# A change to a kernel

A Trainium2 kernel in Tile. Each change is traced through the code before it is run; then its result is given, and at the end why.

## The inputs

From the reference program:

~~~python
D_MODEL = 1024
BATCH = 1
SEQ = 2048
DEPTH = 1
HEAD_DIM = 64
N_MIXERS = 4
GROUP_WIDTH = D_MODEL // N_MIXERS
N_GROUP_HEADS = GROUP_WIDTH // HEAD_DIM
MIX_WIDTH = N_MIXERS * GROUP_WIDTH
N_IN_SLICES = 13
IN_WIDTH = N_IN_SLICES * GROUP_WIDTH
DILATED_PAIRS = ((128, 1), (512, 4), (2048, 16))
ATT_BLOCK = 128
SGU_CHUNK = 128
POOL_SIZES = (2, 4, 8, 16)
POOL_CH = GROUP_WIDTH // len(POOL_SIZES)
RET_CHUNK = 128
NORM_EPS = 1e-6
kernel_name = "hymba_hybrid_dilated_sgu_pool_retention"
_drawn_inputs = setup_inputs
def setup_inputs(seed: int = 0) -> dict:
    key = jax.random.key(seed)
    ks = jax.random.split(key, 12)
    f32 = jnp.float32
    nrm = lambda k, shape: jax.random.normal(k, shape, f32)
    return {
        "x": nrm(ks[0], (BATCH, SEQ, D_MODEL)),
        "pre_g": 1.0 + 0.05 * nrm(ks[1], (DEPTH, D_MODEL)),
        "w_in": nrm(ks[2], (DEPTH, D_MODEL, IN_WIDTH)) * D_MODEL ** -0.5,
        "sgu_g": 1.0 + 0.05 * nrm(ks[3], (DEPTH, GROUP_WIDTH)),
        "sgu_w": nrm(ks[4], (DEPTH, N_GROUP_HEADS, SGU_CHUNK, SGU_CHUNK)) * SGU_CHUNK ** -0.5,
        "sgu_b": 1.0 + 0.05 * nrm(ks[5], (DEPTH, N_GROUP_HEADS, SGU_CHUNK)),
        "pool_w": nrm(ks[6], (DEPTH, len(POOL_SIZES), POOL_CH, POOL_CH)) * POOL_CH ** -0.5,
        "pool_scale": 1.0 + 0.1 * nrm(ks[7], (DEPTH, GROUP_WIDTH)),
        "ret_g": 1.0 + 0.05 * nrm(ks[8], (DEPTH, GROUP_WIDTH)),
        "w_out": nrm(ks[9], (DEPTH, MIX_WIDTH, D_MODEL)) * MIX_WIDTH ** -0.5,
        "post_g": 1.0 + 0.05 * nrm(ks[10], (DEPTH, D_MODEL)),
    }
def setup_inputs(seed=0):
    import zlib
    import numpy as np
    out = dict(_drawn_inputs(seed))
    spreads = {}
    factors = {}
    for name, (base, spread) in spreads.items():
        noise = np.random.default_rng([zlib.crc32(name.encode()), seed]).standard_normal(out[name].shape)
        drawn = base * np.exp(spread * noise) if base else spread * noise
        out[name] = __import__('jax').numpy.asarray(drawn.astype(out[name].dtype))
    for name, factor in factors.items():
        out[name] = (out[name] * factor).astype(out[name].dtype)
    return out
~~~

## The kernel

This version passes the check below.

~~~python
from contextlib import ExitStack
import numpy as np
import concourse.bass as bass
import concourse.tile as tile
from concourse import mybir
from concourse._compat import with_exitstack
F32 = mybir.dt.float32
F32R = mybir.dt.float32r
I32 = mybir.dt.int32
AF = mybir.ActivationFunctionType
ALU = mybir.AluOpType
PSUM = bass.MemoryType.PSUM
DRAM = bass.MemoryType.DRAM
P = 128
SEQ = 2048
DM = 1024
KT = DM // P
GRP = 512
NG = SEQ // GRP
HALF = 1024
HD = 64
EPS = 1e-6
RSQRT_SEED = 0x5F3759DF
POOL_SIZES = (2, 4, 8, 16)
DILS = (1, 4, 16)
COL = {n: i * 256 for i, n in enumerate(
    ("aq", "ak", "av", "ag", "bu", "bv", "bg", "cx", "cg", "dq", "dk", "dv", "dg"))}
C_ID, C_DEC, C_ZETA, C_XI, C_CD, C_INVP, C_CNT, C_MIX = 0, 128, 640, 896, 1152, 1408, 1410, 1442
T_1, T_4, T_16, T_HEAD = 0, 256, 512, 640
MASKED = 1e30
def mix_constants():
    f = np.float32
    c = np.zeros((P, C_MIX), f)
    c[:, C_ID:C_ID + P] = np.eye(P, dtype=f)
    log_g = np.log(f(1.0) - np.exp2(f(-5.0) - np.arange(4, dtype=f))).astype(f)
    i = np.arange(P, dtype=f)
    diff = i[:, None] - i[None, :]
    scale = f(HD ** -0.5)
    for h in range(4):
        p, s = h // 2, h % 2
        dec = np.where(diff >= 0, np.exp(log_g[h] * np.maximum(diff, f(0.0))), f(0.0)).astype(f)
        o = C_DEC + (s * 2 + p) * P
        c[:, o:o + P] = dec.T * scale
        c[:, C_ZETA + h * HD:C_ZETA + (h + 1) * HD] = (np.exp(log_g[h] * (P - 1 - i)).astype(f) * scale)[:, None]
        rows = slice(s * HD, (s + 1) * HD)
        c[rows, C_XI + p * P:C_XI + (p + 1) * P] = np.exp(log_g[h] * (i + 1)).astype(f)[None, :]
        c[rows, C_CD + p * P:C_CD + (p + 1) * P] = np.exp(log_g[h] * f(P)).astype(f)
        c[rows, C_INVP + p] = f(1.0) / f(POOL_SIZES[h])
        t = np.arange(16)
        c[rows, C_CNT + p * 16:C_CNT + (p + 1) * 16] = f(1.0) / np.minimum(t + 1, POOL_SIZES[h]).astype(f)
    return c
def attention_tables():
    f = np.float32
    tab = np.zeros((P, 4, T_HEAD), f)
    pos = np.arange(P)
    p1 = 16 * (pos % 8) + pos // 8
    p4 = 4 * (pos % 32) + pos // 32
    k1 = np.concatenate([p1, P + p1])
    k4 = np.concatenate([np.concatenate([np.arange(32) * 4 + m, P + np.arange(32) * 4 + m]) for m in range(4)])
    slopes = np.exp2(f(-8.0) * (np.arange(4, dtype=f) + f(1.0)) / f(4.0)).astype(f)
    for h in range(4):
        for off, qi, ki, dil in ((T_1, p1, k1, 1), (T_4, p4, k4, 4), (T_16, pos, P + pos, 16)):
            dist = qi[:, None] + P - ki[None, :]
            band = (dist >= 0) & (dist <= P)
            tab[:, h, off:off + len(ki)] = np.where(band, -slopes[h] * f(HD ** 0.5) * (dist * dil).astype(f), f(-MASKED))
    return tab.reshape(P, 4 * T_HEAD)
@with_exitstack
def hymba(ctx: ExitStack, tc: tile.TileContext, x, pre_g, w_in, sgu_g, sgu_w, sgu_b, pool_w,
          pool_scale, ret_g, w_out, post_g, cmix, catt, out, dbg=None, npart=8):
    nc = tc.nc
    V, A, G, T, D = nc.vector, nc.scalar, nc.gpsimd, nc.tensor, nc.sync
    def r32(ap):
        return ap.bitcast(F32)
    def mm(o, lhsT, rhs, start, stop):
        T.matmul(o, lhsT, rhs, start=start, stop=stop, skip_group_check=True)
    def transpose(o, i, n=P):
        T.transpose(o, i, ident[:n, :n])
    cp = ctx.enter_context(tc.tile_pool(name="const", bufs=1))
    big = ctx.enter_context(tc.tile_pool(name="big", bufs=4))
    small = ctx.enter_context(tc.tile_pool(name="small", bufs=4))
    acc = ctx.enter_context(tc.tile_pool(name="acc", bufs=2, space=PSUM))
    dram = ctx.enter_context(tc.tile_pool(name="dram", bufs=1, space=DRAM))
    def scratch(name, shape):
        if dbg is not None and name in dbg:
            return dbg[name]
        return dram.tile(shape, F32, name=name)
    qk_d = [[scratch(f"qk{t}{e}", [2, P, SEQ]) for e in range(2)] for t in range(2)]
    v_d = scratch("vd", [4, SEQ, 2 * HD])
    ag_d = [scratch(f"agd{e}", [P, SEQ]) for e in range(2)]
    y_d = [[scratch(f"yd{g}_{e}", [P, 2, GRP]) for e in range(8)] for g in range(NG)]
    part_d = scratch("partd", [SEQ, DM])
    st_d = [scratch(f"std{p}", [2, 2, 3, SEQ]) for p in range(2)]
    f_d = [scratch(f"fd{p}", [2, 3, SEQ]) for p in range(2)]
    ident = cp.tile([P, P], F32, name="ident")
    def rsqrt(o, v, n):
        sh = small.tile([P, 16], I32, tag="rs_i", name="rs_i")[:, :n]
        V.tensor_scalar(sh, v.bitcast(I32), 1, None, ALU.arith_shift_right)
        yi = small.tile([P, 16], I32, tag="rs_y", name="rs_y")[:, :n]
        V.tensor_scalar(yi, sh, -1, RSQRT_SEED, ALU.mult, ALU.add)
        nh = small.tile([P, 16], F32, tag="rs_h", name="rs_h")[:, :n]
        V.tensor_scalar(nh, v, -0.5, None, ALU.mult)
        y = yi.bitcast(F32)
        for it in range(3):
            t = small.tile([P, 16], F32, tag="rs_t", name="rs_t")[:, :n]
            V.tensor_tensor(t, y, y, ALU.mult)
            V.tensor_tensor(t, t, nh, ALU.mult)
            y2 = o if it == 2 else small.tile([P, 16], F32, tag="rs_n", name="rs_n")[:, :n]
            V.scalar_tensor_tensor(y2, t, 1.5, y, ALU.add, ALU.mult)
            y = y2
    with ExitStack() as c1:
        k1 = c1.enter_context(tc.tile_pool(name="k1", bufs=1))
        p1 = c1.enter_context(tc.tile_pool(name="p1", bufs=1, reuse_waits="tile"))
        ps1 = c1.enter_context(tc.tile_pool(name="ps1", bufs=2, space=PSUM, reuse_waits="tile"))
        cm = k1.tile([P, C_MIX - P], F32, name="cm")
        pre_b = k1.tile([P, DM], F32, name="pre_b")
        D.dma_start(ident, cmix[:, :P])
        D.dma_start(pre_b, pre_g[0].partition_broadcast(P))
        dec = cm[:, C_DEC - P:C_ZETA - P].rearrange("j (s p i) -> j s p i", s=2, p=2)
        zeta = cm[:, C_ZETA - P:C_XI - P]
        xi = cm[:, C_XI - P:C_CD - P].rearrange("q (p i) -> q p i", p=2)
        cd = cm[:, C_CD - P:C_INVP - P].rearrange("q (p i) -> q p i", p=2)
        invp = cm[:, C_INVP - P:C_CNT - P]
        cnt = cm[:, C_CNT - P:C_MIX - P].rearrange("q (p t) -> q p t", p=2)
        wsT = k1.tile([P, 4, P], F32, name="wsT")
        b_bc = k1.tile([P, 2, P], F32, name="b_bc")
        ret_b = k1.tile([P, 256], F32, name="ret_b")
        pw = k1.tile([P, 2, P], F32, name="pw")
        cols = k1.tile([P, 2, 2], F32, name="cols")
        sg_col, sc_col = cols[:, 0], cols[:, 1]
        def load_tables():
            D.dma_start(cm, cmix[:, P:])
            D.dma_start(ret_b, ret_g[0].partition_broadcast(P))
            with nc.allow_non_contiguous_dma(reason="512 scalars"):
                D.dma_start(sg_col, sgu_g[0].rearrange("(e p) -> p e", p=P))
                D.dma_start(sc_col, pool_scale[0].rearrange("(e p) -> p e", p=P))
            G.memset(pw, 0.0)
            for h in range(4):
                p, s = h // 2, h % 2
                rows = slice(s * HD, (s + 1) * HD)
                D.dma_start(pw[rows, p, rows], pool_w[0, h])
                D.dma_start(b_bc[rows, p], sgu_b[0, h].partition_broadcast(HD))
            ws = p1.tile([P, 4, P], F32, tag="w2", bufs=W2, name="ws")
            D.dma_start(ws, sgu_w[0].rearrange("g t s -> t g s"))
            for h in range(4):
                pt = ps1.tile([P, 512], F32, tag="pt", bufs=2, name="ps_ws")
                transpose(pt[:, :P], ws[:, h])
                V.tensor_copy(wsT[:, h], pt[:, :P])
                G.affine_select(wsT[:, h], wsT[:, h], [[1, P]], ALU.is_ge, 0.0, base=0, channel_multiplier=-1)
        W2 = 6
        hT = {}
        def prologue(g, step):
            hh = big.tile([P, KT, GRP], F32R, tag="big", name=f"hh{g}")
            hl = big.tile([P, KT, GRP], F32R, tag="big", name=f"hl{g}")
            hT[g] = (hh, hl)
            for t0 in range(0, 4, step):
                xts, ss = [], small.tile([P, 16], F32, tag="ss", name="ss")[:, :step]
                for j in range(step):
                    xt = p1.tile([P, DM], F32, tag="xt", bufs=2, name="xt")
                    t = g * 4 + t0 + j
                    D.dma_start(xt, x[0, t * P:(t + 1) * P])
                    tt = slice((t0 + j) * P, (t0 + j + 1) * P)
                    A.activation(hl[:, :, tt], xt.rearrange("p (k d) -> p k d", k=KT), AF.Square,
                                 accum_out=ss[:, j:j + 1])
                    xts.append(xt)
                rstd = small.tile([P, 16], F32, tag="rstd", name="rstd")[:, :step]
                V.tensor_scalar(ss, ss, 1.0 / DM, EPS, ALU.mult, ALU.add)
                rsqrt(rstd, ss, step)
                for j in range(step):
                    xs = xts[j]
                    V.scalar_tensor_tensor(xs, xs, rstd[:, j:j + 1], pre_b, ALU.mult, ALU.mult)
                    tt = slice((t0 + j) * P, (t0 + j + 1) * P)
                    for kh in range(2):
                        pt = ps1.tile([P, 4, P], F32, tag="pt", bufs=2, name="ps_x")
                        for k in range(4):
                            transpose(pt[:, k], xs[:, (kh * 4 + k) * P:(kh * 4 + k + 1) * P])
                        ks = slice(kh * 4, kh * 4 + 4)
                        A.activation(hh[:, ks, tt], pt, AF.Copy)
                        V.tensor_tensor(hl[:, ks, tt], pt, r32(hh[:, ks, tt]), ALU.subtract)
        w_src = w_in[0].rearrange("(k p) e -> p k e", p=P)
        def weights(col, n):
            w = p1.tile([P, 2, KT, n], F32R, tag=f"w{n}", bufs=3 if n == P else 1, name=f"w{n}")
            kc = KT * P // n
            for k in range(0, KT, kc):
                raw = p1.tile([P, kc, n], F32, tag="raw", bufs=2, name="raw")
                D.dma_start(raw, w_src[:, k:k + kc, col:col + n])
                A.activation(w[:, 0, k:k + kc], raw, AF.Copy)
                V.tensor_tensor(w[:, 1, k:k + kc], raw, r32(w[:, 0, k:k + kc]), ALU.subtract)
            return w
        def proj_t(w, g):
            ps = acc.tile([P, GRP], F32, tag="acc", name="ps_t")
            hh, hl = hT[g]
            for k in range(KT):
                mm(ps, w[:, 0, k], hh[:, k], k == 0, False)
                mm(ps, w[:, 0, k], hl[:, k], False, False)
                mm(ps, w[:, 1, k], hh[:, k], False, k == KT - 1)
            return ps
        def proj_m(w, g, t2):
            ps = acc.tile([P, 2, 256], F32, tag="acc", name="ps_m")
            hh, hl = hT[g]
            for j in range(2):
                tt = slice((t2 * 2 + j) * P, (t2 * 2 + j + 1) * P)
                for k in range(KT):
                    mm(ps[:, j], hh[:, k, tt], w[:, 0, k], k == 0, False)
                    mm(ps[:, j], hh[:, k, tt], w[:, 1, k], False, False)
                    mm(ps[:, j], hl[:, k, tt], w[:, 0, k], False, k == KT - 1)
            return ps
        def w2(name, dt=F32):
            return p1.tile([P, GRP], dt, tag="w2", bufs=W2, name=name)
        def blocked(ap):
            return ap.rearrange("p (b i r) -> p b r i", b=4, r=16)
        def emit_y(y, e, g):
            ys = p1.tile([P, 2, GRP], F32R, tag="ys", bufs=2, name="ys")
            A.activation(ys[:, 0], y, AF.Copy)
            G.tensor_tensor(ys[:, 1], y, r32(ys[:, 0]), ALU.subtract)
            D.dma_start(y_d[g][e], r32(ys))
        def a_values(gs):
            w = weights(COL["av"], 256)
            for g in gs:
                for t2 in range(2):
                    ps = proj_m(w, g, t2).rearrange("p j (h d) -> p j h d", h=4)
                    vt = p1.tile([P, 2, 4, 2, HD], F32R, tag="ys", bufs=2, name="vt")
                    A.activation(vt[:, :, :, 0], ps, AF.Copy)
                    V.tensor_tensor(vt[:, :, :, 1], ps, r32(vt[:, :, :, 0]), ALU.subtract)
                    for j in range(2):
                        t = g * 4 + t2 * 2 + j
                        D.dma_start(v_d[:, t * P:(t + 1) * P].rearrange("h t d -> t h d"),
                                    r32(vt[:, j]).rearrange("p h l d -> p h (l d)"))
        def a_qk(which, e, gs):
            w = weights(COL["aq" if which == 0 else "ak"] + e * P, P)
            for g in gs:
                ps = blocked(proj_t(w, g))
                hi, lo = w2("qk_hi", F32R), w2("qk_lo", F32R)
                hi_b, lo_b = (z.rearrange("p (b r i) -> p b r i", b=4, r=16) for z in (hi, lo))
                A.activation(hi_b, ps, AF.Copy)
                V.tensor_tensor(lo_b, ps, r32(hi_b), ALU.subtract)
                D.dma_start(qk_d[which][e][0, :, g * GRP:(g + 1) * GRP], r32(hi))
                D.dma_start(qk_d[which][e][1, :, g * GRP:(g + 1) * GRP], r32(lo))
        def a_gate(e, gs):
            w = weights(COL["ag"] + e * P, P)
            for g in gs:
                sg = w2("ag_s")
                A.activation(sg.rearrange("p (b r i) -> p b r i", b=4, r=16), blocked(proj_t(w, g)), AF.Silu)
                D.dma_start(ag_d[e][:, g * GRP:(g + 1) * GRP], sg)
        def b_values(gs):
            w = weights(COL["bv"], 256)
            vn = p1.tile([P, 8, 256], F32, tag="hold", bufs=4, name="vn")
            mv = small.tile([P, 8, 2], F32, tag="lnmv", name="lnmv")
            for gi, g in enumerate(gs):
                for t2 in range(2):
                    ps = proj_m(w, g, t2)
                    c = gi * 4 + t2 * 2
                    A.activation(vn[:, c:c + 2], ps, AF.Copy)
                    for j in range(2):
                        st = small.tile([P, 6], F32, tag="lnst", name="lnst")
                        V.bn_stats(st, vn[:, c + j])
                        V.bn_aggr(mv[:, c + j], st)
            var = small.tile([P, 16], F32, tag="lnv", name="lnv")[:, :8]
            rstd = small.tile([P, 16], F32, tag="lnr", name="lnr")[:, :8]
            V.tensor_scalar(var, mv[:, :, 1], 1.0, EPS, ALU.mult, ALU.add)
            rsqrt(rstd, var, 8)
            for c in range(8):
                V.tensor_scalar(vn[:, c], vn[:, c], mv[:, c, 0:1], rstd[:, c:c + 1], ALU.subtract, ALU.mult)
            return vn
        def b_mix(vn, e, gs):
            wu = weights(COL["bu"] + e * P, P)
            t1s = []
            for gi, g in enumerate(gs):
                pm = ps1.tile([P, 4, P], F32, tag="br", bufs=4, name="ps_mix")
                for c in range(4):
                    for s in range(2):
                        h = 2 * e + s
                        mm(pm[s * HD:(s + 1) * HD, c], vn[:, gi * 4 + c, h * HD:(h + 1) * HD], wsT[:, h],
                           c == 0, c == 3)
                t1 = w2("b_t1")
                V.scalar_tensor_tensor(t1.rearrange("p (c t) -> p c t", c=4), pm, sg_col[:, e:e + 1],
                                       b_bc[:, e:e + 1].broadcast_to([P, 4, P]), ALU.mult, ALU.add)
                pu = proj_t(wu, g)
                V.tensor_tensor(t1, pu, t1, ALU.mult)
                t1s.append(t1)
            wg = weights(COL["bg"] + e * P, P)
            for g, t1 in zip(gs, t1s):
                sg = w2("b_sg")
                A.activation(sg, proj_t(wg, g), AF.Silu)
                G.tensor_tensor(t1, t1, sg, ALU.mult)
                emit_y(t1, 2 + e, g)
        halo = [None, None]
        def c_mix(e, gs):
            wx = weights(COL["cx"] + e * P, P)
            pcs = []
            for g in gs:
                xc = p1.tile([P, 16 + GRP], F32, tag="cx", bufs=1, name="c_x")
                if g == 0:
                    G.memset(xc[:, :16], 0.0)
                else:
                    G.tensor_copy(xc[:, :16], halo[e])
                A.activation(xc[:, 16:], proj_t(wx, g), AF.Copy)
                if g + 1 < NG:
                    halo[e] = small.tile([P, 16], F32, tag="halo", bufs=3, name="halo")
                    G.tensor_copy(halo[e], xc[:, GRP:])
                s_ = p1.tile([P, 16 + GRP], F32, tag="cs", bufs=2, name="c_s")
                G.tensor_tensor(s_[:, 1:], xc[:, 1:], xc[:, :-1], ALU.add)
                sums = s_
                lead, w_ = 1, 2
                top = 4 if e == 0 else 16
                while w_ < top:
                    n_ = p1.tile([P, 16 + GRP], F32, tag="cs", bufs=2, name="c_s")
                    lead += w_
                    last = 2 * w_ == top
                    rows = slice(HD, P) if last else slice(0, P)
                    G.tensor_tensor(n_[rows, lead:], sums[rows, lead:], sums[rows, lead - w_:-w_], ALU.add)
                    if last:
                        G.tensor_copy(n_[:HD, 16:], sums[:HD, 16:])
                    sums, w_ = n_, 2 * w_
                pl = w2("c_pl")
                V.scalar_tensor_tensor(pl, sums[:, 16:], invp[:, e:e + 1], xc[:, 16:], ALU.mult, ALU.subtract)
                if g == 0:
                    G.tensor_tensor(sums[:, 16:32], sums[:, 16:32], cnt[:, e], ALU.mult)
                    G.tensor_tensor(pl[:, :16], sums[:, 16:32], xc[:, 16:32], ALU.subtract)
                pc = ps1.tile([P, GRP], F32, tag="br", bufs=4, name="ps_c")
                mm(pc, pw[:, e], pl, True, True)
                pcs.append(pc)
            wg = weights(COL["cg"] + e * P, P)
            for g, pc in zip(gs, pcs):
                sg = w2("c_sg")
                A.activation(sg, proj_t(wg, g), AF.Silu)
                y = w2("c_y")
                V.scalar_tensor_tensor(y, pc, sc_col[:, e:e + 1], sg, ALU.mult, ALU.mult)
                emit_y(y, 4 + e, g)
        state = [None]
        def d_qk(which, gs, dst):
            for e in range(2):
                w = weights(COL["dq" if which == 0 else "dk"] + e * P, P)
                for gi, g in enumerate(gs):
                    ps = proj_t(w, g)
                    o = dst[:, e, gi * GRP:(gi + 1) * GRP]
                    if which == 0:
                        A.activation(o, ps, AF.Copy)
                    else:
                        V.tensor_copy(o, ps)
        def d_vg(which, gs, dst):
            w = weights(COL["dv" if which == 0 else "dg"], 256)
            for gi, g in enumerate(gs):
                for t2 in range(2):
                    ps = proj_m(w, g, t2)
                    o = dst[:, gi * 4 + t2 * 2:gi * 4 + t2 * 2 + 2]
                    A.activation(o, ps, AF.Copy if which == 0 else AF.Silu)
                    if which == 1:
                        G.tensor_tensor(o, o, ret_b.unsqueeze(1).broadcast_to([P, 2, 256]), ALU.mult)
        def d_chunks(gs, q, k, v, sg):
            for gi, g in enumerate(gs):
                of = p1.tile([P, 4, 4, HD], F32, tag="of", bufs=1, name="d_of")
                mv = small.tile([P, 16, 2], F32, tag="dmv", name="dmv")
                for c in range(4):
                    n = gi * 4 + c
                    tt = slice(n * P, (n + 1) * P)
                    if state[0] is None:
                        state[0] = p1.tile([P, 2, P], F32, tag="st", bufs=2, name="d_st")
                        G.memset(state[0], 0.0)
                    st = state[0]
                    qx = p1.tile([P, 2, P], F32, tag="qx", bufs=1, name="d_qx")
                    G.tensor_tensor(qx, q[:, :, tt], xi, ALU.mult)
                    it = w2("d_in").rearrange("j (s p i) -> j s p i", s=2, p=2)
                    for s in range(2):
                        pi = ps1.tile([P, 2, P], F32, tag="br", bufs=4, name="ps_in")
                        rows = slice(s * HD, (s + 1) * HD)
                        for p in range(2):
                            mm(pi[:, p], k[rows, p, tt], q[rows, p, tt], True, True)
                        V.tensor_tensor(it[:, s], pi, dec[:, s], ALU.mult)
                    pk = ps1.tile([P, 2, P], F32, tag="br", bufs=4, name="ps_k")
                    for p in range(2):
                        transpose(pk[:, p], k[:, p, tt])
                    kz = p1.tile([P, 256], F32, tag="kz", bufs=1, name="d_kz")
                    V.tensor_tensor(kz, pk.rearrange("j p d -> j (p d)"), zeta, ALU.mult)
                    po = ps1.tile([P, 256], F32, tag="br", bufs=4, name="ps_of")
                    for p in range(2):
                        mm(po[:, p * P:(p + 1) * P], qx[:, p], st[:, p], p == 0, False)
                    for h in range(4):
                        hs = slice(h * HD, (h + 1) * HD)
                        mm(po[:, hs], it[:, h % 2, h // 2], v[:, n, hs], False, h == 3)
                    A.activation(of[:, c], po.rearrange("i (h e) -> i h e", h=4), AF.Copy)
                    for h in range(4):
                        bs = small.tile([P, 6], F32, tag="dbs", name="dbs")
                        V.bn_stats(bs, of[:, c, h])
                        V.bn_aggr(mv[:, c * 4 + h], bs)
                    if g * 4 + c < 15:
                        pv = ps1.tile([P, 2, HD], F32, tag="br", bufs=4, name="ps_kv")
                        for h in range(4):
                            hs = slice(h * HD, (h + 1) * HD)
                            mm(pv[(h % 2) * HD:(h % 2 + 1) * HD, h // 2], kz[:, hs], v[:, n, hs], h < 2, h >= 2)
                        ns = p1.tile([P, 2, P], F32, tag="st", bufs=2, name="d_st")
                        G.tensor_tensor(ns, st, cd, ALU.mult)
                        for s in range(2):
                            rows = slice(s * HD, (s + 1) * HD)
                            V.tensor_tensor(ns[rows, :, rows], pv[rows], ns[rows, :, rows], ALU.add)
                        state[0] = ns
                var = small.tile([P, 16], F32, tag="dvar", name="dvar")
                rstd = small.tile([P, 16], F32, tag="drs", name="drs")
                V.tensor_scalar(var, mv[:, :, 1], 1.0, EPS, ALU.mult, ALU.add)
                rsqrt(rstd, var, 16)
                for c in range(4):
                    for h in range(4):
                        u = c * 4 + h
                        V.tensor_scalar(of[:, c, h], of[:, c, h], mv[:, u, 0:1], rstd[:, u:u + 1],
                                        ALU.subtract, ALU.mult)
                ofv = of.rearrange("i c h e -> i c (h e)")
                G.tensor_tensor(ofv, ofv, sg[:, gi * 4:gi * 4 + 4], ALU.mult)
                for e in range(2):
                    py = ps1.tile([P, GRP], F32, tag="br", bufs=4, name="ps_yd")
                    for c in range(4):
                        transpose(py[:, c * P:(c + 1) * P], ofv[:, c, e * P:(e + 1) * P])
                    ys = p1.tile([P, 2, GRP], F32R, tag="ys", bufs=2, name="ys")
                    A.activation(ys[:, 0], py, AF.Copy)
                    V.tensor_tensor(ys[:, 1], py, r32(ys[:, 0]), ALU.subtract)
                    D.dma_start(y_d[g][6 + e], r32(ys))
        for half in range(2):
            gs = (half * 2, half * 2 + 1)
            for g in gs:
                prologue(g, 1 if g == 0 else 2)
                if g == 0:
                    w_first = None
            a_values(gs)
            if half == 0:
                load_tables()
            dq = p1.tile([P, 2, HALF], F32, tag="hold", bufs=4, name="d_q")
            dk = p1.tile([P, 2, HALF], F32, tag="hold", bufs=4, name="d_k")
            d_qk(0, gs, dq)
            d_qk(1, gs, dk)
            dv = p1.tile([P, 8, 256], F32, tag="hold", bufs=4, name="d_v")
            d_vg(0, gs, dv)
            for e in range(2):
                a_qk(0, e, gs)
            dg = p1.tile([P, 8, 256], F32, tag="hold", bufs=4, name="d_g")
            d_vg(1, gs, dg)
            d_chunks(gs, dq, dk, dv, dg)
            for e in range(2):
                a_qk(1, e, gs)
            vn = b_values(gs)
            for e in range(2):
                a_gate(e, gs)
            for e in range(2):
                b_mix(vn, e, gs)
            for e in range(2):
                c_mix(e, gs)
    p2 = ctx.enter_context(tc.tile_pool(name="p2", bufs=1, reuse_waits="tile"))
    ps2 = ctx.enter_context(tc.tile_pool(name="ps2", bufs=2, space=PSUM, reuse_waits="tile"))
    post_b = p2.tile([P, DM], F32, name="post_b")
    D.dma_start(post_b, post_g[0].partition_broadcast(P))
    wo_src = w_out[0].rearrange("(e p) d -> p e d", p=P)
    wo = {}
    def out_weights(i):
        hi = big.tile([P, 4, DM], F32R, tag="big", name=f"wo_hi{i}")
        lo = big.tile([P, 4, DM], F32R, tag="big", name=f"wo_lo{i}")
        for e in range(4):
            raw = p2.tile([P, DM], F32, tag="z", bufs=3, name="wo_raw")
            D.dma_start(raw, wo_src[:, i * 4 + e])
            A.activation(hi[:, e], raw, AF.Copy)
            G.tensor_tensor(lo[:, e], raw, r32(hi[:, e]), ALU.subtract)
            wo[i * 4 + e] = (hi[:, e], lo[:, e])
    def attention(p):
        o = p2.tile([P, 3, SEQ], F32, tag="o", bufs=1, name="att_o")
        st = p2.tile([P, 2, 96], F32, tag="stat", bufs=2, name="att_st")
        k2b = p2.tile([P, SEQ], F32R, tag="m8", bufs=6, name="k2b")
        for s in range(2):
            rows = slice(s * HD, (s + 1) * HD)
            D.dma_start(r32(k2b[rows]), qk_d[1][p][1, rows])
        for s in range(2):
            h = 2 * p + s
            rows = slice(s * HD, (s + 1) * HD)
            other = slice((1 - s) * HD, (2 - s) * HD)
            q2 = p2.tile([P, SEQ], F32R, tag="m8", bufs=6, name="q2")
            k2a = p2.tile([P, SEQ], F32R, tag="m8", bufs=6, name="k2a")
            D.dma_start(r32(q2[rows]), qk_d[0][p][0, rows])
            D.dma_start(r32(q2[other]), qk_d[0][p][1, rows])
            for z in (rows, other):
                D.dma_start(r32(k2a[z]), qk_d[1][p][0, rows])
            tab = p2.tile([P, T_HEAD], F32, tag="tab", bufs=2, name="tab")
            D.dma_start(tab, catt[:, h * T_HEAD:(h + 1) * T_HEAD])
            for b, dil in enumerate(DILS):
                vt = p2.tile([P, 16, 2 * HD], F32R, tag="m8", bufs=6, name="att_v")
                if dil == 1:
                    for n4 in range(16):
                        pass
                    src = v_d[h].rearrange("(n i r) d -> r i n d", r=16, i=8)
                    for r in range(16):
                        D.dma_start(r32(vt[r * 8:(r + 1) * 8]), src[r])
                elif dil == 4:
                    src = v_d[h].rearrange("(j i m c) d -> j m i c d", j=4, m=4, c=4)
                    for j in range(4):
                        for m in range(4):
                            D.dma_start(r32(vt[m * 32:(m + 1) * 32, j * 4:j * 4 + 4]), src[j, m])
                else:
                    D.dma_start(r32(vt), v_d[h].rearrange("(i r) d -> i r d", r=16))
                qb = q2
                if dil != 1:
                    qb = p2.tile([P, SEQ], F32R, tag="m8", bufs=6, name="q2b")
                    if dil == 4:
                        src, dst = (z.rearrange(pat, j=4, w=4, m=4, c=4) for z, pat in (
                            (q2, "p (j w m c i) -> p c m j w i"), (qb, "p (j c m w i) -> p c m j w i")))
                        for c in range(4):
                            for m in range(4):
                                V.tensor_copy(dst[:, c, m], r32(src[:, c, m]))
                    else:
                        V.tensor_copy(qb.rearrange("p (r w i) -> p r w i", r=16, i=8),
                                      r32(q2).rearrange("p (w r i) -> p r w i", r=16, i=8))
                branch(p, s, b, dil, qb, k2a, k2b, vt, tab, o, st)
        combine(p, o, st)
    def branch(p, s, b, dil, q2, k2a, k2b, vt, tab, o, st):
        rows = slice(s * HD, (s + 1) * HD)
        other = slice((1 - s) * HD, (2 - s) * HD)
        if dil == 1:
            chains = [range(16)]
        elif dil == 4:
            chains = [[j * 4 + c for j in range(4)] for c in range(4)]
        else:
            chains = [[r] for r in range(16)]
        def qv(t, n):
            if dil == 1:
                return t[:, n * P:(n + 1) * P]
            if dil == 4:
                j, c = n // 4, n % 4
                return t.rearrange("p (w m c i) -> p c m w i", m=4, c=4, i=8)[:, c, :, j * 4:(j + 1) * 4]
            return t.rearrange("p (w r i) -> p r w i", r=16, i=8)[:, n]
        def kv(t, n, prev):
            if not prev:
                return qv(t, n)
            if dil == 1:
                return t[:, (n - 1) * P:(n + 1) * P]
            j, c = n // 4, n % 4
            return t.rearrange("p (w m c i) -> p c m w i", m=4, c=4, i=8)[:, c, :, (j - 1) * 4:(j + 1) * 4]
        t1 = tab[:, T_1:T_4]
        t4 = tab[:, T_4:T_16]
        t16 = tab[:, T_16:T_HEAD]
        def cur(t):
            return t[:, P:] if dil == 1 else t.rearrange("p (m w i) -> p m w i", m=4, w=2)[:, :, 1]
        def probs(n, prev):
            w = 256 if prev else P
            ps = ps2.tile([P, 256], F32, tag="s", bufs=2, name="ps_s")[:, :w]
            mm(ps, q2[:, n * P:(n + 1) * P], kv(k2a, n, prev), True, False)
            mm(ps, q2[rows, n * P:(n + 1) * P], kv(k2b[rows], n, prev), False, True)
            sc = p2.tile([P, 256], F32, tag="sc", bufs=3, name="att_s")[:, :w]
            pr = p2.tile([P, 256], F32, tag="pr", bufs=4, name="att_p")[:, :w]
            col = (b * 2 + s) * 16 + n
            if dil == 16:
                bias = t16
            elif prev:
                bias = t1 if dil == 1 else t4
            else:
                bias = cur(t1 if dil == 1 else t4)
            if dil == 4 and not prev:
                i0, o0 = (z.rearrange("p (m i) -> p m i", m=4) for z in (ps, sc))
            else:
                i0, o0 = ps, sc
            V.tensor_tensor_reduce(out=o0, in0=i0, in1=bias, scale=-(HD ** -0.5), scalar=3e38, op0=ALU.add, op1=ALU.min,
                                   accum_out=st[:, 0, col:col + 1])
            pi, po_ = sc, pr
            if dil == 4 and prev:
                pi = sc.rearrange("p (m w i) -> p w m i", m=4, w=2)
                po_ = pr.rearrange("p (w m i) -> p w m i", m=4, w=2)
            A.activation(po_, pi, AF.Exp, bias=st[:, 0, col:col + 1], scale=-1.0,
                         accum_out=st[:, 1, col:col + 1])
            return pr
        def finish(po, n4):
            tmp = p2.tile([P, GRP], F32, tag="ot", bufs=1, name="att_t")
            A.activation(tmp[rows], po[other], AF.Copy)
            if dil == 1:
                dst = o[rows, b, n4[0] * P:(n4[0] + 4) * P]
                V.tensor_tensor(dst, po[rows], tmp[rows], ALU.add)
                return
            if dil == 4:
                dst = o[rows, b].rearrange("p (j w m c i) -> p c j m w i", j=4, w=4, m=4, c=4)[:, n4[0] % 4]
                for j in range(4):
                    i0, i1 = (z[rows, j * P:(j + 1) * P].rearrange("p (m w i) -> p m w i", m=4, w=4)
                              for z in (po, tmp))
                    V.tensor_tensor(dst[:, j], i0, i1, ALU.add)
                return
            dst = o[rows, b].rearrange("p (w r i) -> p r w i", r=16, i=8)[:, n4[0]:n4[0] + 4]
            i0, i1 = (z[rows].rearrange("p (r w i) -> p r w i", r=4, i=8) for z in (po, tmp))
            V.tensor_tensor(dst, i0, i1, ALU.add)
        if dil == 16:
            for r0 in range(0, 16, 4):
                po = ps2.tile([P, GRP], F32, tag="o", bufs=2, name="ps_o")
                pt = ps2.tile([P, GRP], F32, tag="t", bufs=2, name="ps_pt")
                for j in range(4):
                    transpose(pt[:, j * P:(j + 1) * P], probs(r0 + j, False))
                hi = p2.tile([P, GRP], F32R, tag="pthi", bufs=2, name="pt_hi")
                lo = p2.tile([P, GRP], F32R, tag="ptlo", bufs=2, name="pt_lo")
                A.activation(hi, pt, AF.Copy)
                V.tensor_tensor(lo, pt, r32(hi), ALU.subtract)
                for j in range(4):
                    js = slice(j * P, (j + 1) * P)
                    mm(po[:, js], vt[:, r0 + j], hi[:, js], j == 0, False)
                    mm(po[:, js], vt[:, r0 + j], lo[:, js], False, j == 3)
                finish(po, list(range(r0, r0 + 4)))
            return
        for chain in chains:
            pr = {}
            po = {}
            def get(i):
                if i < len(chain) and i not in pr:
                    pr[i] = probs(chain[i], i > 0)
            def bank(i):
                if i // 4 not in po:
                    po[i // 4] = ps2.tile([P, GRP], F32, tag="o", bufs=2, name="ps_o")
                    return po[i // 4], True
                return po[i // 4], False
            for i0 in range(0, len(chain), 2):
                for i in (i0, i0 + 1, i0 + 2):
                    get(i)
                pt = ps2.tile([P, GRP], F32, tag="t", bufs=2, name="ps_pt")
                wd = 512 if i0 + 2 < len(chain) else 384
                for j in range(2):
                    own = pr[i0 + j]
                    transpose(pt[:, j * 256:j * 256 + P], own[:, P:] if i0 + j else own)
                    if i0 + j + 1 < len(chain):
                        transpose(pt[:, j * 256 + P:(j + 1) * 256], pr[i0 + j + 1][:, :P])
                hi = p2.tile([P, GRP], F32R, tag="pthi", bufs=2, name="pt_hi")[:, :wd]
                lo = p2.tile([P, GRP], F32R, tag="ptlo", bufs=2, name="pt_lo")[:, :wd]
                A.activation(hi, pt[:, :wd], AF.Copy)
                V.tensor_tensor(lo, pt[:, :wd], r32(hi), ALU.subtract)
                for j in range(2):
                    i = i0 + j
                    vb = vt[:, chain[i]]
                    more = i + 1 < len(chain)
                    if more and i % 4 != 3:
                        bk, first = bank(i)
                        cs = slice((i % 4) * P, (i % 4 + 2) * P)
                        mm(bk[:, cs], vb, hi[:, j * 256:(j + 1) * 256], first, False)
                        mm(bk[:, cs], vb, lo[:, j * 256:(j + 1) * 256], False, False)
                    else:
                        bk, first = bank(i)
                        cs = slice((i % 4) * P, (i % 4 + 1) * P)
                        mm(bk[:, cs], vb, hi[:, j * 256:j * 256 + P], first, False)
                        mm(bk[:, cs], vb, lo[:, j * 256:j * 256 + P], False, True)
                        if more:
                            bk, first = bank(i + 1)
                            mm(bk[:, :P], vb, hi[:, j * 256 + P:(j + 1) * 256], True, False)
                            mm(bk[:, :P], vb, lo[:, j * 256 + P:(j + 1) * 256], False, False)
                    if i % 4 == 3:
                        finish(po.pop(i // 4), chain[i - 3:i + 1])
    def combine(p, o, st):
        for stat in range(2):
            pt = ps2.tile([P, GRP], F32, tag="t", bufs=2, name="ps_st")
            transpose(pt[:96, :P], st[:, stat])
            sT = p2.tile([96, P], F32, tag="sT", bufs=2, name="sT")
            V.tensor_copy(sT[:32], pt[:32, :P])
            V.tensor_copy(sT[32:64].rearrange("q (w m i) -> q m w i", w=4, m=4),
                          pt[32:64, :P].rearrange("q (m w i) -> q m w i", w=4, m=4))
            V.tensor_copy(sT[64:], pt[64:96, :P])
            for s in range(2):
                for b, dil in enumerate(DILS):
                    r0 = (b * 2 + s) * 16
                    dst = st_d[p][stat, s, b]
                    if dil == 1:
                        D.dma_start(dst.rearrange("(n q) -> n q", n=16), sT[r0:r0 + 16])
                    elif dil == 4:
                        for j in range(4):
                            D.dma_start(dst.rearrange("(j k c i) -> j c k i", j=4, k=16, c=4)[j],
                                        sT[r0 + j * 4:r0 + j * 4 + 4].rearrange("c (k i) -> c k i", i=8))
                    else:
                        D.dma_start(dst.rearrange("(w r i) -> r w i", r=16, i=8),
                                    sT[r0:r0 + 16].rearrange("r (w i) -> r w i", i=8))
        for s in range(2):
            sv = p2.tile([P, 2, 3, 16], F32, tag="sv", bufs=2, name="sv")
            for stat in range(2):
                D.dma_start(sv[:, stat], st_d[p][stat, s].rearrange("b (q f) -> q b f", f=16))
            nm = small.tile([P, 16], F32, tag="nm", name="nm")
            V.tensor_tensor(nm, sv[:, 0, 0], sv[:, 0, 1], ALU.min)
            V.tensor_tensor(nm, nm, sv[:, 0, 2], ALU.min)
            df = small.tile([P, 3, 16], F32, tag="df", name="df")
            V.tensor_tensor(df, sv[:, 0], nm.unsqueeze(1).broadcast_to([P, 3, 16]), ALU.subtract)
            ew = small.tile([P, 3, 16], F32, tag="ew", name="ew")
            A.activation(ew, df, AF.Exp, scale=-1.0)
            V.tensor_tensor(df, ew, sv[:, 1], ALU.mult)
            V.tensor_tensor(nm, df[:, 0], df[:, 1], ALU.add)
            V.tensor_tensor(nm, nm, df[:, 2], ALU.add)
            V.reciprocal(nm, nm)
            V.tensor_tensor(ew, ew, nm.unsqueeze(1).broadcast_to([P, 3, 16]), ALU.mult)
            D.dma_start(f_d[p][s].rearrange("b (q f) -> q b f", f=16), ew)
        for g in range(NG):
            cs = slice(g * GRP, (g + 1) * GRP)
            fb = p2.tile([P, 3, GRP], F32, tag="fb", bufs=1, name="fb")
            for s in range(2):
                D.dma_start(fb[s * HD:(s + 1) * HD], f_d[p][s, :, cs].partition_broadcast(HD))
            sg = p2.tile([P, GRP], F32, tag="sga", bufs=1, name="sga")
            D.dma_start(sg, ag_d[p][:, cs])
            G.tensor_tensor(fb[:, 1], fb[:, 1], o[:, 1, cs], ALU.mult)
            G.tensor_tensor(fb[:, 2], fb[:, 2], o[:, 2, cs], ALU.mult)
            V.tensor_tensor(fb[:, 0], fb[:, 0], o[:, 0, cs], ALU.mult)
            V.tensor_tensor(fb[:, 0], fb[:, 0], fb[:, 1], ALU.add)
            V.tensor_tensor(fb[:, 0], fb[:, 0], fb[:, 2], ALU.add)
            y = p2.tile([P, GRP], F32, tag="ya", bufs=1, name="ya")
            V.tensor_tensor(y.rearrange("p (n i r) -> p n r i", n=4, r=16),
                            fb[:, 0].rearrange("p (n r i) -> p n r i", n=4, r=16),
                            sg.rearrange("p (n r i) -> p n r i", n=4, r=16), ALU.mult)
            ys = p2.tile([P, 2, GRP], F32R, tag="z", bufs=3, name="ysa")
            A.activation(ys[:, 0], y, AF.Copy)
            G.tensor_tensor(ys[:, 1], y, r32(ys[:, 0]), ALU.subtract)
            D.dma_start(y_d[g][p], r32(ys))
    def out_proj(t, es):
        g, tt = t // 4, slice((t % 4) * P, (t % 4 + 1) * P)
        yt = {}
        for es_, n in (((2, 3, 4, 5, 6, 7), 6), ((0, 1), 2)):
            if es_[0] in es:
                t_ = p2.tile([P, n, 2, P], F32R, tag=f"yt{n}", bufs=1, name=f"yt{n}")
                for i, e in enumerate(es_):
                    D.dma_start(r32(t_[:, i]), y_d[g][e][:, :, tt])
                    yt[e] = t_[:, i]
        res = []
        for n in range(2):
            ps = acc.tile([P, GRP], F32, tag="acc", name="ps_out")
            ns = slice(n * GRP, (n + 1) * GRP)
            for i, e in enumerate(es):
                hi, lo = wo[e]
                mm(ps, yt[e][:, 0], hi[:, ns], i == 0, False)
                mm(ps, yt[e][:, 0], lo[:, ns], False, False)
                mm(ps, yt[e][:, 1], hi[:, ns], False, i == len(es) - 1)
            res.append(ps)
        return res
    def partial(t):
        z = p2.tile([P, DM], F32, tag="z", bufs=3, name="z")
        for n, ps in enumerate(out_proj(t, (2, 3, 4, 5, 6, 7))):
            A.activation(z[:, n * GRP:(n + 1) * GRP], ps, AF.Copy)
        D.dma_start(part_d[t * P:(t + 1) * P], z)
    def final(t, have):
        z = p2.tile([P, DM], F32, tag="z", bufs=3, name="z")
        if have:
            D.dma_start(z, part_d[t * P:(t + 1) * P])
        for n, ps in enumerate(out_proj(t, (0, 1) if have else (2, 3, 4, 5, 6, 7, 0, 1))):
            ns = slice(n * GRP, (n + 1) * GRP)
            if have:
                V.tensor_tensor(z[:, ns], ps, z[:, ns], ALU.add)
            else:
                A.activation(z[:, ns], ps, AF.Copy)
        xr = p2.tile([P, DM], F32, tag="xr", bufs=1, name="xr")
        D.dma_start(xr, x[0, t * P:(t + 1) * P])
        ss = small.tile([P, 16], F32, tag="ss2", name="ss2")[:, :1]
        sq = p2.tile([P, DM], F32, tag="fb", bufs=1, name="sq")
        A.activation(sq, z, AF.Square, accum_out=ss)
        V.tensor_scalar(ss, ss, 1.0 / DM, EPS, ALU.mult, ALU.add)
        rstd = small.tile([P, 16], F32, tag="rstd2", name="rstd2")[:, :1]
        rsqrt(rstd, ss, 1)
        V.scalar_tensor_tensor(z, z, rstd, post_b, ALU.mult, ALU.mult)
        G.tensor_tensor(z, z, xr, ALU.add)
        D.dma_start(out[0, t * P:(t + 1) * P], z)
    out_weights(1)
    out_weights(0)
    for p in range(2):
        attention(p)
    for t in range(npart):
        partial(t)
    for t in range(SEQ // P):
        final(t, t < npart)
_INS = ["x", "pre_g", "w_in", "sgu_g", "sgu_w", "sgu_b", "pool_w", "pool_scale", "ret_g", "w_out", "post_g"]
_OUTS = [((1, SEQ, DM), "float32")]
def kernel(**inputs):
    import concourse.bacc as _bacc
    from concourse.bass_utils import run_bass_kernel_spmd as _run
    nc = _bacc.Bacc("TRN2", target_bir_lowering=False, num_devices=1)
    arrays, args = {}, []
    named = [(n, np.ascontiguousarray(inputs[n])) for n in _INS]
    named += [("cmix", mix_constants()), ("catt", attention_tables())]
    for name, a in named:
        arrays[f"in_{name}_dram"] = a
        args.append(nc.dram_tensor(f"in_{name}_dram", a.shape, mybir.dt.from_np(a.dtype), kind="ExternalInput").ap())
    for i, (shape, dtype) in enumerate(_OUTS):
        args.append(nc.dram_tensor(f"out_{i}_dram", shape, mybir.dt.from_np(np.dtype(dtype)),
                                   kind="ExternalOutput").ap())
    with tile.TileContext(nc) as tc:
        hymba(tc, *args)
    r = _run(nc, [arrays], core_ids=[0])
    return r.results[0]["out_0_dram"]
~~~

## The check

Each version is built for the chip and then run in the instruction-level simulator with its race detector on. The run must end, and the outputs must be finite and agree with the reference within bounds. A version can fail by a data race, a semaphore race, a deadlock, NaN or inf, wrong values, a read of memory that it has not written, or a refusal by the build. The simulator fills memory that was never written with NaN and refuses most reads of bytes that still belong to an earlier tile. Tile gives a tile its slot at its first write; tiles of one tag take their slots in the order in which the code first writes them, while other ready work may be reordered; a deadlock over slots is found when the kernel is built.

## Change 1, to the kernel above

~~~diff
--- before.py
+++ after.py
@@ -451,7 +451,7 @@
         hi = big.tile([P, 4, DM], F32R, tag="big", name=f"wo_hi{i}")
         lo = big.tile([P, 4, DM], F32R, tag="big", name=f"wo_lo{i}")
         for e in range(4):
-            raw = p2.tile([P, DM], F32, tag="z", bufs=3, name="wo_raw")
+            raw = p2.tile([P, DM], F32, tag="z", bufs=2, name="wo_raw")
             D.dma_start(raw, wo_src[:, i * 4 + e])
             A.activation(hi[:, e], raw, AF.Copy)
             G.tensor_tensor(lo[:, e], raw, r32(hi[:, e]), ALU.subtract)
@@ -692,7 +692,7 @@
             V.tensor_tensor(y.rearrange("p (n i r) -> p n r i", n=4, r=16),
                             fb[:, 0].rearrange("p (n r i) -> p n r i", n=4, r=16),
                             sg.rearrange("p (n r i) -> p n r i", n=4, r=16), ALU.mult)
-            ys = p2.tile([P, 2, GRP], F32R, tag="z", bufs=3, name="ysa")
+            ys = p2.tile([P, 2, GRP], F32R, tag="ysa", bufs=1, name="ysa")
             A.activation(ys[:, 0], y, AF.Copy)
             G.tensor_tensor(ys[:, 1], y, r32(ys[:, 0]), ALU.subtract)
             D.dma_start(y_d[g][p], r32(ys))
@@ -717,12 +717,12 @@
             res.append(ps)
         return res
     def partial(t):
-        z = p2.tile([P, DM], F32, tag="z", bufs=3, name="z")
+        z = p2.tile([P, DM], F32, tag="z", bufs=2, name="z")
         for n, ps in enumerate(out_proj(t, (2, 3, 4, 5, 6, 7))):
             A.activation(z[:, n * GRP:(n + 1) * GRP], ps, AF.Copy)
         D.dma_start(part_d[t * P:(t + 1) * P], z)
     def final(t, have):
-        z = p2.tile([P, DM], F32, tag="z", bufs=3, name="z")
+        z = p2.tile([P, DM], F32, tag="z", bufs=2, name="z")
         if have:
             D.dma_start(z, part_d[t * P:(t + 1) * P])
         for n, ps in enumerate(out_proj(t, (0, 1) if have else (2, 3, 4, 5, 6, 7, 0, 1))):
@@ -731,10 +731,10 @@
                 V.tensor_tensor(z[:, ns], ps, z[:, ns], ALU.add)
             else:
                 A.activation(z[:, ns], ps, AF.Copy)
-        xr = p2.tile([P, DM], F32, tag="xr", bufs=1, name="xr")
+        xr = p2.tile([P, DM], F32, tag="sq", bufs=1, name="xr")
         D.dma_start(xr, x[0, t * P:(t + 1) * P])
         ss = small.tile([P, 16], F32, tag="ss2", name="ss2")[:, :1]
-        sq = p2.tile([P, DM], F32, tag="fb", bufs=1, name="sq")
+        sq = p2.tile([P, DM], F32, tag="sq", bufs=1, name="sq")
         A.activation(sq, z, AF.Square, accum_out=ss)
         V.tensor_scalar(ss, ss, 1.0 / DM, EPS, ALU.mult, ALU.add)
         rstd = small.tile([P, 16], F32, tag="rstd2", name="rstd2")[:, :1]
~~~

### Trace

1. The hunks in order.
   - `out_weights`: `wo_raw` [P, 1024] F32, tag "z", `bufs` 3 to 2.
   - `combine`: `ysa` [P, 2, 512] F32R leaves tag "z" for a new tag "ysa", `bufs=1`.
   - `partial`: `z`, tag "z", `bufs` 3 to 2.
   - `final`: `z`, tag "z", `bufs` 3 to 2.
   - `final`: `xr` moves from tag "xr" to tag "sq", `bufs=1`. `sq` moves from tag "fb" to tag "sq", `bufs=1`.
   - No PSUM bank, shape or index is altered.

2. Space in `p2`, per partition. Tag "z" goes from 3 x 4096 to 2 x 4096 bytes, a drop of 4096. Tag "ysa" adds 2 x 512 x 4 = 4096. Tag "xr" drops 4096 and tag "sq" adds 4096. Tag "fb" stays at 3 x 512 x 4 = 6144, since `fb` was already its largest tile. The net change is 0 bytes, so the pool needs the same space as before.

3. Does `wo_raw` with two slots stall? Trips e = 0 and e = 1 take slots 0 and 1. Trip e = 2 waits for the readers of raw 0: `A.activation(hi[:, e], raw, AF.Copy)` and `G.tensor_tensor(lo[:, e], raw, ...)`. Both depend only on raw 0's DMA and on `big` slots, and the `tensor_tensor` also on `hi` from the activation. The last trip, i = 0 and e = 3, is the eighth raw tile and waits for the sixth in the same way. No reader of an older raw needs a newer one, so this drains.

4. Does `ysa` with one slot stall? Trip g = 0 writes `ys[:, 0]` on ScalarE, then `ys[:, 1]` on GpSimd, then a DMA reads it into `y_d[0][p]`. Trip g = 1 first writes its tile once that DMA is complete, and the DMA waits on nothing later. The last trip, g = 3 of p = 1, follows the same rule. Both halves are written before the DMA reads them. This is only slower.

5. Does tag "z" with two slots stall in `partial` and `final`? For t = 0 and 1 in `partial`, z takes both slots. At t = 2 it waits for the store of t = 0 to `part_d`. That store depends on the two ScalarE copies of the same tile. In `final`, each z is held until `D.dma_start(out[0, ...], z)` of its own t. One z is live per call, so the reduced count by itself makes no cycle; whether each call reaches its store depends on step 6.

6. Can `xr` and `sq` share a single slot? The code of `final(0, True)` in order:
   - `D.dma_start(xr, x[0, t * P:(t + 1) * P])` is the first write of tag "sq" and takes its only slot.
   - `A.activation(sq, z, AF.Square, accum_out=ss)` is the first write of `sq`, under the same tag. It needs the slot, so it waits until every accessor of `xr` is done.
   - `G.tensor_tensor(z, z, xr, ALU.add)` is the last accessor of `xr`, and stands below the activation.

   What does that GpSimd add need? It reads z as written by `V.scalar_tensor_tensor(z, z, rstd, post_b, ...)`. That needs `rstd` from `rsqrt(rstd, ss, 1)`, which needs the scaled `ss`. The value of `ss` comes from `accum_out=ss` on the very activation that waits for the slot. The chain closes: `sq` waits for the release of `xr`, the release waits for the add, and the add waits for the activation that writes `sq`.

7. Could reordering open the cycle by letting `sq` take the slot first? The DMA into `xr` has no producer to wait for and stands first in the code. Tiles of one tag are first written in code order, so `xr` precedes `sq` on any schedule. A middle trip such as t = 9 with `have` False has the same three lines, and so has t = 15; the first trip already stops. Before the change `sq` was in tag "fb", whose previous tiles ended in the multiplies of `combine` or in an earlier `sq`, so nothing of its own call held the slot.

8. Are the operands of the moved tiles legal and written? `xr` and `sq` are both [P, 1024] F32 in SBUF, used by DMA, ScalarE and GpSimd as before. GpSimd touches no PSUM here, and `xr` is written by its own DMA under its own name. No new operand fault appears.

9. Weighing: the changes to "z" and "ysa" look only slower, and space is unchanged. The single slot of tag "sq" asks for two tiles that must be live together within one call of `final`. That holds on every schedule from t = 0. A slot cycle of this kind is found at build, before any value could be compared, so the forecast is a deadlock.

Verdict before the run: it deadlocks (chance of passing: 2 in 100).

### Result

The version deadlocked.

~~~text
DeadlockException: Deadlock detected!
Tile sq_9617 (needed by I-9618, InstActivation from kernel.py::738) is waiting for a slot of tag 'sq' (without tag= or offset=, a tile's tag is its name) of pool 'p2' (bufs=1); all of that tag's slots are held by xr_9614.
Tile z_9695 (needed by I-9696, InstDMACopy from kernel.py::727) is waiting for a slot of tag 'z' (without tag= or offset=, a tile's tag is its name) of pool 'p2' (bufs=2); all of that tag's slots are held by z_9593, z_9644.
Tile yt6_10095 (needed by I-10096, InstDMACopy from kernel.py::706) is waiting for a slot of tag 'yt6' (without tag= or offset=, a tile's tag is its name) of pool 'p2' (bufs=1); all of that tag's slots are held by yt6_10002.
Tile yt2_9799 (needed by I-9800, InstDMACopy from kernel.py::706) is waiting for a slot of tag 'yt2' (without tag= or offset=, a tile's tag is its name) of pool 'p2' (bufs=1); all of that tag's slots are held by yt2_9748.
Tile ps_out_9751 (needed by I-9752, InstMatmult from kernel.py::75) is waiting for a slot of tag 'acc' of pool 'acc' (bufs=2); all of that tag's slots are held by ps_out_9700, ps_out_9707.
If the tiles on a line above must be live at the same time, raise bufs= for their tag or give some of them another tag.
  line 768, in kernel: with tile.TileContext(nc) as tc:
~~~

## Trying a fix

Step 6 found it: `sq_9617`, needed by activation I-9618, waits for tag "sq" with bufs=1, held by `xr_9614`. The waits on `z_9695`, `yt6_10095`, `yt2_9799` and `ps_out_9751` queue behind it. The two tiles need lifetimes that do not overlap.

~~~diff
--- before.py
+++ after.py
@@ -732,9 +732,9 @@
             else:
                 A.activation(z[:, ns], ps, AF.Copy)
-        xr = p2.tile([P, DM], F32, tag="sq", bufs=1, name="xr")
-        D.dma_start(xr, x[0, t * P:(t + 1) * P])
         ss = small.tile([P, 16], F32, tag="ss2", name="ss2")[:, :1]
         sq = p2.tile([P, DM], F32, tag="sq", bufs=1, name="sq")
         A.activation(sq, z, AF.Square, accum_out=ss)
+        xr = p2.tile([P, DM], F32, tag="sq", bufs=1, name="xr")
+        D.dma_start(xr, x[0, t * P:(t + 1) * P])
         V.tensor_scalar(ss, ss, 1.0 / DM, EPS, ALU.mult, ALU.add)
         rstd = small.tile([P, 16], F32, tag="rstd2", name="rstd2")[:, :1]
~~~

`sq` is now written first and has no reader, so the activation itself frees the slot. The DMA into `xr` follows, and the add releases it before the next call's `sq`. Every wait then points backwards in the code. The values and the 4096 bytes of the tag are unchanged. The remaining risk is a cycle that this one hid among the two "z" slots or the single "ysa" slot, but each of those tiles drains without a later one. Chance of passing: 95 in 100.

The patched version passed the check.

The pass confirms that with `sq` written before the DMA into `xr`, the build finds no slot cycle and the outputs agree with the reference; the patched version was not run on a chip. The patch cures the fault and keeps every tag and slot count of the change. It gives up an overlap: the load of `xr` can no longer run before or beside the Square activation.

## Why change 1 failed

The deciding rule is that a slot passes on only after all accessors of its holder, so two tiles of a single-slot tag cannot both be needed at once. It comes from Tile's release of a tile, which depends on every accessor. In the original kernel `xr` and `sq` also had one slot each, but under different tags, "xr" and "fb", so the late add on `xr` never held the slot that `sq` needed.

On a chip. The build stops while the instructions are being ordered, so no program exists and nothing reaches a chip.

The trace in hindsight. The forecast was right. Step 6 decided it and holds, as does step 7 on the order of first writes. Step 7's "the first trip already stops" fits the ids: the z tiles are 51 apart (9593, 9644, 9695), and eight such strides from z_9593 give 10001, just before yt6_10002, the "yt6" tile of the first call with `have` False, t = 8. So z_9593 belongs to t = 0. Step 2 recounts to the same net of 0 bytes. Steps 3 to 5 are borne out by the patched version, which passed with "z" at two slots and "ysa" at one.

To carry over. When a change leaves a tag with fewer slots than the tiles that use it, check for each tile that must wait for a slot whether any accessor of the tile that holds it, reader or writer, depends directly or through other tiles on the instruction that first writes the waiting tile.
